# A change to a kernel

A Trainium2 kernel in Tile. Each change is traced through the code before it is run; then its result is given, and at the end why.

## The inputs

From the reference program:

~~~python
D_MODEL = 1024
BATCH = 1
SEQ = 1024
DEPTH = 2
HEAD_DIM = 64
ROPE_THETA = 10000.0
EPS = 1e-6
N_MIXERS = 2
DIL_GROUPS = ((128, 1), (512, 4), (2048, 16))
N_DIL_GROUPS = len(DIL_GROUPS)
DIL_HEADS = D_MODEL // HEAD_DIM
DIL_WIDTH = DIL_HEADS * HEAD_DIM
DIL_IN = 3 * N_DIL_GROUPS * DIL_WIDTH + DIL_WIDTH
DIFF_HEADS = D_MODEL // HEAD_DIM // 2
DIFF_QK_DIM = HEAD_DIM
DIFF_V_DIM = 2 * HEAD_DIM
DIFF_WIDTH = DIFF_HEADS * DIFF_V_DIM
DIFF_QK_WIDTH = 2 * DIFF_HEADS * DIFF_QK_DIM
DIFF_IN = 2 * DIFF_QK_WIDTH + 2 * DIFF_WIDTH
Q_BLOCK = 128
N_DIL_LAYERS = (DEPTH + 1) // 2
N_DIFF_LAYERS = DEPTH // 2
kernel_name = "hybrid_dilated_diff_attention_trunk"
_drawn_inputs = setup_inputs
def setup_inputs(seed: int = 0) -> dict:
    key = jax.random.key(seed)
    ks = jax.random.split(key, 12)
    f32 = jnp.float32
    x = jax.random.normal(ks[0], (BATCH, SEQ, D_MODEL), f32)
    norm_pre = 1.0 + 0.05 * jax.random.normal(ks[1], (DEPTH, D_MODEL), f32)
    norm_post = 1.0 + 0.05 * jax.random.normal(ks[2], (DEPTH, D_MODEL), f32)
    dil_w_in = jax.random.normal(ks[3], (N_DIL_LAYERS, D_MODEL, DIL_IN), f32) * D_MODEL ** -0.5
    dil_w_out = jax.random.normal(ks[4], (N_DIL_LAYERS, DIL_WIDTH, D_MODEL), f32) * DIL_WIDTH ** -0.5
    diff_w_in = jax.random.normal(ks[5], (N_DIFF_LAYERS, D_MODEL, DIFF_IN), f32) * D_MODEL ** -0.5
    diff_w_out = jax.random.normal(ks[6], (N_DIFF_LAYERS, DIFF_WIDTH, D_MODEL), f32) * DIFF_WIDTH ** -0.5
    diff_lambda_q1 = 0.1 * jax.random.normal(ks[7], (N_DIFF_LAYERS, DIFF_QK_DIM), f32)
    diff_lambda_k1 = 0.1 * jax.random.normal(ks[8], (N_DIFF_LAYERS, DIFF_QK_DIM), f32)
    diff_lambda_q2 = 0.1 * jax.random.normal(ks[9], (N_DIFF_LAYERS, DIFF_QK_DIM), f32)
    diff_lambda_k2 = 0.1 * jax.random.normal(ks[10], (N_DIFF_LAYERS, DIFF_QK_DIM), f32)
    diff_subln = 1.0 + 0.05 * jax.random.normal(ks[11], (N_DIFF_LAYERS, DIFF_V_DIM), f32)
    return {"x": x, "norm_pre": norm_pre, "norm_post": norm_post,
            "dil_w_in": dil_w_in, "dil_w_out": dil_w_out,
            "diff_w_in": diff_w_in, "diff_w_out": diff_w_out,
            "diff_lambda_q1": diff_lambda_q1, "diff_lambda_k1": diff_lambda_k1,
            "diff_lambda_q2": diff_lambda_q2, "diff_lambda_k2": diff_lambda_k2,
            "diff_subln": diff_subln}
def setup_inputs(seed=0):
    import zlib
    import numpy as np
    out = dict(_drawn_inputs(seed))
    spreads = {}
    factors = {'diff_lambda_q2': 23.962,
     'diff_lambda_k2': 46.168,
     'diff_lambda_q1': 8.0,
     'diff_lambda_k1': 8.0}
    for name, (base, spread) in spreads.items():
        noise = np.random.default_rng([zlib.crc32(name.encode()), seed]).standard_normal(out[name].shape)
        drawn = base * np.exp(spread * noise) if base else spread * noise
        out[name] = __import__('jax').numpy.asarray(drawn.astype(out[name].dtype))
    for name, factor in factors.items():
        out[name] = (out[name] * factor).astype(out[name].dtype)
    return out
~~~

## The kernel

This version passes the check below.

~~~python
import math
from contextlib import ExitStack
import numpy as np
import concourse.bass as bass
import concourse.tile as tile
from concourse import mybir
from concourse._compat import with_exitstack
F32 = mybir.dt.float32
F32R = mybir.dt.float32r
AF = mybir.ActivationFunctionType
ALU = mybir.AluOpType
AX = mybir.AxisListType
PSUM = bass.MemoryType.PSUM
DRAM = bass.MemoryType.DRAM
P = 128
T = 1024
D = 1024
KT = D // P
NB = T // P
HD = 64
NG = 3
EPS = 1e-6
FAR = 1.0e30
QSCALE = HD ** -0.5
LAMBDA_INIT = 0.8 - 0.6 * math.exp(-0.3 * 1)
SQ_SHIFT = 2.0 ** -32
SQ_CLAMP = 2.0 ** 72
SQ_LIMIT = 2.0 ** 64
LEAD0, LATE0 = 2.4, 1
LEAD1, LATE1 = 2.4, 2
VALUES_AFTER = {2: 1, 4: 2, 6: 3}
SPAN, LAG, LAG_O, LAG_N, LAG_G = 0.85, 0.3, 0.2, 0.1, 0.15
EARLY = 4
HELD = 2
LAG_T, LAG_P = 3, 5
def tables():
    tok = np.arange(T)
    expo = -np.arange(0, HD, 2, dtype=np.float32) / np.float32(HD)
    freqs = np.power(np.float32(10000.0), expo).astype(np.float32)
    ang = (tok.astype(np.float32)[None, :] * freqs[:, None]).astype(np.float32)
    cos, sin = np.cos(ang).astype(np.float32), np.sin(ang).astype(np.float32)
    sc = np.float32(-QSCALE)
    cos = np.stack([cos * sc, cos * sc, cos, cos], axis=1).reshape(128, T)
    sin = np.stack([sin * sc, sin * sc, sin, sin], axis=1).reshape(128, T)
    def add(ok):
        return np.where(ok, 0.0, FAR).astype(np.float32)
    p = np.arange(128)
    prev = add(p[None, :] >= p[:, None])
    cur = add(p[None, :] <= p[:, None])
    pair = add((p[None, :] <= p[:, None]) & ((p[None, :] - p[:, None]) % 2 == 0))
    zero = np.zeros((128, 512), np.float32)
    return {
        "cos": np.ascontiguousarray(cos),
        "sin": np.ascontiguousarray(sin),
        "masks": np.ascontiguousarray(np.concatenate([prev, cur, pair], axis=1)),
        "maskd": np.ascontiguousarray(np.concatenate([zero, cur], axis=1)),
        "ident": np.eye(128, dtype=np.float32),
    }
def laid_out(dil, diff):
    def c(t, *axes):
        return np.ascontiguousarray(t.transpose(axes))
    qk0 = dil[:, : 6 * D].reshape(KT, P, 2, NG, 8, 2, 2, 32)
    v0 = dil[:, 6 * D : 9 * D].reshape(KT, P, NG, 2, 512)
    g0 = dil[:, 9 * D :].reshape(KT, P, 8, P)
    qk1 = diff[:, : 2 * D].reshape(KT, P, 2, 8, 2, 2, 32)
    v1 = diff[:, 2 * D : 3 * D].reshape(KT, P, 4, 256)
    g1 = diff[:, 3 * D :].reshape(KT, P, 8, P)
    return {
        "dil_qk": c(qk0, 4, 3, 6, 1, 0, 7, 2, 5).reshape(8 * NG, 2, P, KT, P),
        "dil_v": c(v0, 2, 3, 1, 0, 4),
        "dil_g": c(g0, 2, 1, 0, 3),
        "diff_qk": c(qk1, 3, 5, 1, 0, 6, 2, 4).reshape(8, 2, P, KT, P),
        "diff_v": c(v1, 2, 1, 0, 3),
        "diff_g": c(g1, 2, 1, 0, 3),
    }
@with_exitstack
def trunk(ctx: ExitStack, tc: tile.TileContext, a: dict, out: bass.AP):
    nc = tc.nc
    ctx.enter_context(tc.manual_schedule(engines={mybir.EngineType.PE}))
    x_v = a["x"][0].rearrange("(n p) c -> n p c", p=P)
    out_v = out[0].rearrange("(n p) c -> n p c", p=P)
    dram = ctx.enter_context(tc.tile_pool(name="dram", bufs=1, space=DRAM))
    v0_d = dram.tile([NG, T, 16, P], F32, name="v0_d")
    v1_d = dram.tile([8, NB, P, 2 * P], F32, name="v1_d")
    st_d = dram.tile([16, NG, 2, T], F32, name="st_d")
    wt_d = dram.tile([16, NG, T], F32, name="wt_d")
    y_d = [dram.tile([KT, 2, P, T], F32, name=f"y_d{l}") for l in range(2)]
    sil_d = [dram.tile([KT, P, T], F32, name=f"sil_d{l}") for l in range(2)]
    qk_d = dram.tile([32, 2, 2, 2, 2, 32, T], F32, name="qk_d")
    h1_d = dram.tile([NB, P, D], F32, name="h1_d")
    keep = ctx.enter_context(tc.tile_pool(name="keep", bufs=1))
    wp = ctx.enter_context(tc.tile_pool(name="wp", bufs=3))
    ps = ctx.enter_context(tc.tile_pool(name="ps", bufs=2, space=PSUM))
    XH = keep.tile([P, KT, T], F32R, name="XH")
    XL = keep.tile([P, KT, T], F32R, name="XL")
    ident = keep.tile([P, P], F32, name="ident")
    nc.sync.dma_start(ident, a["ident"])
    half_neg = keep.tile([P, 4], F32, name="half_neg")
    nc.vector.memset(half_neg, -0.5)
    def low(eng, o, full, hi):
        return eng.tensor_tensor(o, full, hi.bitcast(F32), ALU.subtract)
    turn = [0]
    def alt():
        turn[0] += 1
        return nc.vector if turn[0] % 2 else nc.gpsimd
    def rstd(pool, ss, scale, tag):
        v = pool.tile([P, 1], F32, tag=tag + "v", name="v")
        r = pool.tile([P, 1], F32, tag=tag + "r", name="r")
        nc.vector.tensor_scalar(v, ss, scale, EPS, ALU.mult, ALU.add)
        nc.gpsimd.tensor_tensor(r, v, half_neg[:, 0:1], ALU.pow)
        return r
    def normed(pool, rows, g_b, bufs=None):
        ss = pool.tile([P, 1], F32, tag="ss", name="ss")
        xn = pool.tile([P, D], F32, tag="xn", name="xn", bufs=bufs)
        nc.scalar.activation(xn, rows, AF.Square, accum_out=ss)
        r = rstd(pool, ss, 1.0 / D, "pre")
        nc.vector.scalar_tensor_tensor(xn, rows, r, g_b, ALU.mult, ALU.mult)
        return xn
    def to_xt(xn, n, tag):
        for c in range(2):
            pt = ps.tile([P, 512], F32, tag=tag, name="pt_x")
            for j in range(4):
                kt = 4 * c + j
                nc.tensor.transpose(
                    out=pt[:, ts(j)], in_=xn[:, ts(kt)], identity=ident
                )
            src = pt.rearrange("p (j q) -> p j q", j=4)
            hi = XH[:, 4 * c : 4 * c + 4, ts(n)]
            nc.scalar.copy(hi, src)
            low(nc.vector, XL[:, 4 * c : 4 * c + 4, ts(n)], src, hi)
    def exp_table():
        tc.keep_in_program_order(nc.scalar.preload_act_table_set("exp_and_others"))
    def ts(j, w=P):
        return slice(j * w, (j + 1) * w)
    def bcast_row(pool, src, tag):
        t = pool.tile([P, D], F32, tag=tag, name=tag, bufs=1)
        nc.sync.dma_start(t, src.partition_broadcast(P))
        return t
    def raw_tile(shape):
        return wp.tile(shape, F32, tag="raw", name="raw", bufs=2)
    def w_tiles(shape):
        return (
            wp.tile(shape, F32R, tag="wh", name="wh"),
            wp.tile(shape, F32R, tag="wl", name="wl"),
        )
    def split(wh, wl, raw, eng=None):
        nc.scalar.copy(wh, raw)
        low(eng or alt(), wl, raw, wh)
    def load(w, shape, raw=None):
        raw = raw or raw_tile(shape)
        nc.sync.dma_start(raw, w)
        return raw
    def v_weights(pool, tags, w, n, step, eng, raw=lambda: None):
        parts = []
        for c in range(0, KT, 4):
            wh, wl = (pool.tile([P, 4, n], F32R, tag=t, name=t) for t in tags)
            for k in range(0, 4, step):
                split(wh[:, k : k + step], wl[:, k : k + step],
                      load(w[:, c + k : c + k + step, :], [P, step, n], raw()), eng)
            parts.append((wh, wl))
            yield 0
        yield parts
    def v_block(parts, n, b, o, first, last):
        k = 0
        for c in range(2):
            for j in range(4):
                wh, wl = (t[:, j, :] for t in parts[c])
                xh, xl = (t[:, 4 * c + j, ts(b)] for t in (XH, XL))
                for l, r_ in ((xh, wh), (xh, wl), (xl, wh)):
                    nc.tensor.matmul(o, lhsT=l, rhs=r_, start=first and k == 0,
                                     stop=last and k == 3 * KT - 1, skip_group_check=True)
                    k += 1
                    yield n
    latest = {}
    written = set()
    def qk_unit(pool, unit, w, sub=1, on_pool=False):
        tiles = []
        for half in range(2):
            wh, wl = w_tiles([P, KT, P])
            split(wh, wl, load(w[half], [P, KT, P]), None if on_pool else nc.gpsimd)
            tiles.append((wh, wl))
        r = [pool.tile([P, T], F32, tag="r", name="r", bufs=3 - on_pool) for _ in range(2)]
        for c in range(2):
            tok = ts(c, 512)
            pp = []
            for half in range(2):
                o = ps.tile([P, 512], F32, tag="pj", name="pqk")
                yield from project(o, *tiles[half], tok)
                pp.append(o)
            nat = (lambda t: t) if sub == 1 else (lambda t: t.rearrange("p (a r) -> p a r", r=sub))
            put = lambda t: t.rearrange("p (r c a) -> p c a r", r=sub, c=2)[:, c]
            if sub == 1:
                put = lambda t: t[:, tok]
            x, eng = pp, nc.vector
            if on_pool:
                x, eng = [pool.tile([P, 512], F32, tag="x", name="x") for _ in range(2)], nc.gpsimd
                for i in range(2):
                    nc.scalar.copy(x[i], pp[i])
            t1, t2, t3, t4 = (
                pool.tile([P, 512], F32, tag="t", name="t", bufs=3 - on_pool) if i < 2 or not on_pool
                else x[i - 2] for i in range(4))
            eng.tensor_mul(t1, x[0], cos[:, tok])
            eng.tensor_mul(t3, x[0], sin[:, tok])
            eng.tensor_mul(t2, x[1], sin[:, tok])
            nc.gpsimd.tensor_sub(put(r[0]), nat(t1), nat(t2))
            eng.tensor_mul(t4, x[1], cos[:, tok])
            latest[nc.gpsimd] = nc.gpsimd.tensor_add(put(r[1]), nat(t4), nat(t3)).ins
        written.add(unit)
        for e in range(2):
            rh = pool.tile([P, T], F32R, tag="rh", name="rh")
            nc.scalar.copy(rh, r[e])
            eng = nc.vector if on_pool or unit in (22, 23) else nc.gpsimd
            latest[eng] = low(eng, r[e].bitcast(F32R), r[e], rh).ins
            for i, t in enumerate((rh.bitcast(F32), r[e])):
                nc.sync.dma_start(qk_d[unit, :, :, i, e].rearrange("s h f t -> f (s h) t"), t)
    def heads_in(pool, unit, h):
        qh, ql, ka = (pool.tile([P, T], F32R, tag=t, name=t) for t in ("qh", "ql", "ka"))
        for t, e in ((qh, 0), (ql, 1)):
            for i in range(2):
                nc.sync.dma_start(
                    t[64 * i : 64 * i + 64].bitcast(F32), qk_d[unit, 0, h, e].rearrange("e f t -> (e f) t"))
        nc.sync.dma_start(ka.bitcast(F32), qk_d[unit, 1, h].rearrange("l e f t -> (l e f) t"))
        return qh, ql, ka
    def project(o, wh, wl, tok):
        for kt in range(KT):
            for k, (l, r_) in enumerate(((wh, XH), (wh, XL), (wl, XH))):
                nc.tensor.matmul(o, lhsT=l[:, kt, :], rhs=r_[:, kt, tok],
                                 start=kt == 0 and k == 0, stop=kt == KT - 1 and k == 2)
                yield 512
    def gate_units(pool, layer, w, fs, eng=None, prepare=None):
        for f in fs:
            wh, wl = w_tiles([P, KT, P])
            split(wh, wl, load(w[f], [P, KT, P]), eng)
            if prepare and f == fs[-1]:
                prepare()
            for c in range(2):
                o = ps.tile([P, 512], F32, tag="pj", name="pg")
                yield from project(o, wh, wl, ts(c, 512))
                if prepare and f == fs[-1]:
                    load_early(layer, c)
                yield f, c, o
    def gates(pool, layer, w, fs):
        for v in gate_units(pool, layer, w, fs, nc.vector):
            if type(v) is tuple:
                f, c, o = v
                s = pool.tile([P, 512], F32, tag="sil", name="sil", bufs=2)
                nc.scalar.activation(s, o, AF.Silu)
                nc.sync.dma_start(sil_d[layer][f, :, ts(c, 512)], s)
                written.add(("gate", layer, f))
            else:
                yield v
    def late_gates(pool, layer, w, fs, prepare):
        s = pool.tile([P, len(fs), T], F32, tag="r", name="sil", bufs=3 - layer)
        for v in gate_units(pool, layer, w, fs, None, prepare):
            if type(v) is tuple:
                f, c, o = v
                nc.scalar.copy(s[:, f - fs[0], ts(c, 512)], o)
            else:
                yield v
        nc.scalar.activation(s[:, : len(fs)], s[:, : len(fs)], AF.Silu)
        for i, f in enumerate(fs):
            nc.sync.dma_start(sil_d[layer][f], s[:, i])
            written.add(("gate", layer, f))
    def run(gen):
        for _ in gen:
            pass
    class Filler:
        UNIT = 2 * KT * 6 * 512
        def __init__(self, gen, units, end, lead, values, gates):
            self.gen, self.spent, self.end = gen, 0, end
            self.units, self.lead = units, lead
            self.first = lead * self.UNIT
            self.main = units * self.UNIT + values * KT * NB * 3 * 256
            self.late = (gates * KT * 6 + EARLY * (NB - HELD) * 6) * 512
        def step(self):
            cost = next(self.gen, -1)
            if cost == -1:
                self.gen = None
            else:
                self.spent += cost or 0
            return cost
        def at(self, done):
            turn = self.units - self.lead
            goal = self.first + min(done / turn, 1.0) * (self.main - self.first)
            if done > turn:
                goal += (done - turn) / (self.end - turn) * self.late
            while self.gen is not None and self.spent < goal:
                if self.step() is None:
                    return
        def until(self, what):
            while what not in written:
                self.step()
        def rest(self):
            while self.gen is not None:
                self.step()
    r_bufs = {}
    stored = set()
    def put_y(layer, kt, c, y, hi, eng=None):
        tok = ts(c, 512)
        if kt == KT - 1:
            nc.scalar.copy(XH[:, kt, tok], y)
            low(nc.vector, XL[:, kt, tok], y, XH[:, kt, tok])
            return
        hi = hi.bitcast(F32R)
        if eng is None:
            nc.scalar.copy(hi, y)
        else:
            eng.tensor_copy(hi, y)
        low(eng or nc.vector, y.bitcast(F32R), y, hi)
        for e, part in enumerate((hi.bitcast(F32), y)):
            nc.sync.dma_start(y_d[layer][kt, e, :, tok], part)
        if c:
            stored.add((layer, kt))
    def out_block(n, banks, kt, wh, wl, first, last):
        for c in range(2):
            for k, (l, r_) in enumerate(((XH, wh), (XH, wl), (XL, wh))):
                nc.tensor.matmul(
                    banks[c], lhsT=l[:, kt, ts(n)], rhs=r_[:, ts(c, 512)],
                    start=first and k == 0, stop=last and k == 2,
                )
                yield 512
    def out_banks(n):
        return [ps.tile([P, 512], F32, tag=("pj", "s", "u")[n % 3], name="po") for _ in range(2)]
    def load_y(layer, kt):
        for e, x in enumerate((XH, XL)):
            nc.sync.dma_start(x[:, kt, :].bitcast(F32), y_d[layer][kt, e])
    def load_early(layer, c):
        for b in (2 * c, 2 * c + 1):
            for e, x in enumerate((XH, XL)):
                nc.sync.dma_start(
                    x[:, :EARLY, ts(b, 256)].bitcast(F32),
                    y_d[layer][:EARLY, e, :, ts(b, 256)].rearrange("k p t -> p k t"))
    def partial(n):
        return [x[:, :EARLY, ts(n)].bitcast(F32) for x in (XH, XL)]
    def quarters(t):
        return t.rearrange("p (j q) -> p j q", j=EARLY)
    def out_weights(pool, w, kt):
        tags = {2: ("rh", "rh"), 4: ("qh", "ql"), 5: ("r", "r"), 6: ("ka", "ka")}
        if kt in tags:
            tiles = [pool.tile([P, D], F32 if t == "r" else F32R, tag=t, name="ow", bufs=2 if t != "r" else r_bufs[pool])
                     for t in tags[kt]]
            tiles = [t.bitcast(F32R) for t in tiles] if kt == 5 else tiles
        else:
            tiles = w_tiles([P, D])
        raw = raw_tile([P, D])
        nc.sync.dma_start(raw, w[ts(kt), :])
        split(*tiles, raw)
        return tiles
    def out_early(pool, layer, w, ws):
        ws[EARLY - 1] = out_weights(pool, w, EARLY - 1)
        for n in range(NB):
            if n == NB - HELD:
                while ("heads", layer) not in written:
                    yield None
                for kt in range(EARLY, KT - 1):
                    ws[kt] = out_weights(pool, w, kt)
            parts = []
            for c in range(2):
                bank = ps.tile([P, 512], F32, tag="pj", name="pe")
                for kt in range(EARLY):
                    wh, wl = ws[kt]
                    for k, (l, r_) in enumerate(((XH, wh), (XH, wl), (XL, wh))):
                        nc.tensor.matmul(
                            bank, lhsT=l[:, kt, ts(n)], rhs=r_[:, ts(c, 512)],
                            start=kt == 0 and k == 0, stop=kt == EARLY - 1 and k == 2)
                        yield 512
                t = pool.tile([P, 512], F32, tag="t", name="part", bufs=3 - layer)
                nc.scalar.copy(t, bank)
                parts.append(t)
            for o, t in zip(partial(n), parts):
                nc.sync.dma_start(o, quarters(t))
        ws[KT - 1] = out_weights(pool, w, KT - 1)
        banks = ws["banks"] = out_banks(0)
        for kt in range(EARLY, KT - 1):
            while (layer, kt) not in stored:
                yield None
            load_y(layer, kt)
            yield from out_block(0, banks, kt, *ws[kt], kt == EARLY, False)
    def out_rest(held, finish, early=None):
        later, bs = [], {0: held["banks"]}
        def start(n):
            bs[n] = out_banks(n)
            for kt in range(EARLY, KT - 1):
                run(out_block(n, bs[n], kt, *held[kt], kt == EARLY, False))
        for n in (1, 2):
            start(n)
        for n in range(NB):
            if n > 2:
                start(n)
            run(out_block(n, bs[n], KT - 1, *held[KT - 1], False, True))
            later.append(finish(n, *bs.pop(n)))
            if n == 4 and early:
                early()
            if n >= 4:
                f = later.pop(0)
                if f is not None:
                    f()
        return later
    def post_norm(pool, n, p0, p1, g_b, res, eng):
        s2 = pool.tile([P, 2], F32, tag="s2", name="s2")
        ss = pool.tile([P, 1], F32, tag="pss", name="pss")
        t = pool.tile([P, D], F32, tag="pn", name="pn")
        q = pool.tile([P, D], F32, tag="pq", name="pq")
        for c, (p_, part) in enumerate(zip((p0, p1), partial(n))):
            nc.vector.tensor_add(quarters(t[:, ts(c, 512)]), quarters(p_), part)
            nc.scalar.activation(q[:, ts(c, 512)], t[:, ts(c, 512)], AF.Square, accum_out=s2[:, c : c + 1])
        nc.vector.tensor_add(ss, s2[:, 0:1], s2[:, 1:2])
        r = rstd(pool, ss, 1.0 / D, "post")
        nc.vector.scalar_tensor_tensor(t, t, r, g_b, ALU.mult, ALU.mult)
        eng.tensor_add(res, t, res)
        return res
    SUB = (1, 4, 8)
    def by_residue(t, sub):
        return t.rearrange("p (a r) -> p r a", r=sub)
    with tc.tile_pool(name="v0", bufs=3) as vp:
        def values0(g, u, **kw):
            for parts in v_weights(vp, ("vwh", "vwl"), a["dil_v"][g, u], 512, 2, nc.vector, **kw):
                if parts == 0:
                    yield 0
            for b in range(NB):
                pv = ps.tile([P, 512], F32, tag="pj", name="pv")
                yield from v_block(parts, 512, b, pv, True, True)
                vs = vp.tile([P, 8, 2, HD], F32R, tag="v", name="vs")
                src = pv.rearrange("p (h f) -> p h f", h=8)
                nc.scalar.copy(vs[:, :, 0, :], src)
                low(nc.vector, vs[:, :, 1, :], src, vs[:, :, 0, :])
                nc.sync.dma_start(
                    v0_d[g, ts(b), 8 * u : 8 * u + 8, :], vs.rearrange("p h e f -> p h (e f)").bitcast(F32))
        with tc.tile_pool(name="start", bufs=2, side="right") as sp:
            blocks, g_b = [], None
            v = values0(0, 0, raw=lambda: sp.tile([P, 2, 512], F32, tag="raw", name="raw", bufs=4))
            for n in range(NB):
                xb = sp.tile([P, D], F32, tag="xb", name="xb", bufs=4)
                nc.sync.dma_start(xb, x_v[n])
                blocks.append(xb)
                if n == 0:
                    g_b = bcast_row(sp, a["norm_pre"][0], "g_b")
                    next(v)
                    next(v)
            for n in range(NB):
                to_xt(normed(sp, blocks[n], g_b), n, "pt")
                for _ in range(24):
                    next(v)
            run(v)
        run(values0(0, 1))
        run(gates(vp, 0, a["dil_g"], range(8 - LATE0)))
        for g in (1, 2):
            for u in range(2):
                run(values0(g, u))
    turn_p = ctx.enter_context(tc.tile_pool(name="turn", bufs=1, side="right"))
    cos = turn_p.tile([P, T], F32, name="cos")
    sin = turn_p.tile([P, T], F32, name="sin")
    nc.sync.dma_start(cos, a["cos"])
    nc.sync.dma_start(sin, a["sin"])
    exp_table()
    ep_stack = ctx.enter_context(ExitStack())
    ep = ep_stack.enter_context(tc.tile_pool(name="early0", bufs=2, side="right"))
    r_bufs[ep] = 3
    with tc.tile_pool(name="l0", bufs=2) as lp:
        masks = lp.tile([P, 384], F32, tag="masks", name="masks", bufs=1)
        nc.sync.dma_start(masks, a["masks"])
        mask = [masks[:, 0:256], masks[:, 0:256], masks[:, 256:384]]
        class Head:
            def __init__(self, pr, g, h):
                self.pr, self.g, self.h = pr, g, h
                self.pb, self.pt, self.parts = {}, {}, {}
            def load(self):
                self.fin = heads_in(ep, NG * self.pr + self.g, self.h)
                self.vt = lp.tile([P, NB, P], F32R, tag="v", name="vt")
                v = v0_d[self.g, :, 2 * self.pr + self.h, :]
                if self.g == 1:
                    o = self.vt.rearrange("k (r j) c -> k r j c", r=4).bitcast(F32)
                    v = v.rearrange("(j k r) c -> k r j c", j=2, r=4)
                    for j in range(2):
                        nc.sync.dma_start(o[:, :, j], v[:, :, j])
                else:
                    v = v.rearrange("(b k) c -> k b c" if self.g == 0 else "(k b) c -> k b c", b=NB)
                    nc.sync.dma_start(self.vt.bitcast(F32), v)
            def column(self, b):
                return 4 * (b % 2) + b // 2 if self.g == 1 else b
            def keys(self, b):
                alone = self.g == 2 or (b == 0 if self.g == 0 else b % 2 == 0)
                return (b, 1) if alone else (b - 1, 2)
            def scores(self, c):
                qh, ql, ka = self.fin
                st = self.st
                sc = ps.tile([P, 512], F32, tag="s", name="sc")
                pm = lp.tile([P, 512], F32, tag="pm", name="pm", bufs=4)
                cost = 0
                jobs = []
                for b in (2 * c, 2 * c + 1):
                    k0, nk = self.keys(b)
                    w_ = nk * P
                    cols = slice(256 * (b % 2), 256 * (b % 2) + w_)
                    kv = ka[:, k0 * P : k0 * P + w_]
                    for k, q in enumerate((qh, ql)):
                        nc.tensor.matmul(sc[:, cols], lhsT=q[:, ts(b)], rhs=kv, start=k == 0, stop=k == 1)
                        cost += 256
                    for i in range(nk):
                        self.pb[b, k0 + i] = pm[:, cols.start + i * P : cols.start + (i + 1) * P]
                    jobs.append((cols, w_, self.column(b)))
                for cols, w_, j in jobs:
                    m = mask[self.g]
                    nc.vector.tensor_tensor_reduce(
                        pm[:, cols], sc[:, cols], m[:, m.shape[1] - w_ :], 1.0, 3.0e38,
                        ALU.add, ALU.min, st[:, 0, j : j + 1])
                    nc.scalar.activation(
                        pm[:, cols], pm[:, cols], AF.Exp, bias=st[:, 0, j : j + 1],
                        scale=-1.0, accum_out=st[:, 1, j : j + 1])
                return cost
            def transposes(self, c):
                tp = ps.tile([P, 512], F32, tag="pt", name="tp")
                n = 0
                for kb in (2 * c, 2 * c + 1):
                    for b in (kb, kb + 1):
                        if (b, kb) in self.pb:
                            self.pt[kb, b] = n
                            nc.tensor.transpose(out=tp[:, ts(n)], in_=self.pb.pop((b, kb)), identity=ident)
                            n += 1
                w_ = n * P
                pp = lp.tile([P, 2, 512], F32R, tag="pp", name="pp")
                nc.scalar.copy(pp[:, 0, :w_], tp[:, :w_])
                low(nc.vector, pp[:, 1, :w_], tp[:, :w_], pp[:, 0, :w_])
                self.parts[c] = pp
            def product(self, c):
                if self.g == 2:
                    self.alone(c)
                    return
                if c == 0:
                    self.up = [None, None]
                for kb in (2 * c, 2 * c + 1):
                    for half in range(2):
                        qs = [b for b in range(4 * half, 4 * half + 4) if (kb, b) in self.pt]
                        if not qs:
                            continue
                        first = self.up[half] is None
                        if first:
                            self.up[half] = ps.tile([P, 512], F32, tag="u", name="up")
                        at = self.pt[kb, qs[0]]
                        for e in range(2):
                            nc.tensor.matmul(
                                self.up[half][:, (qs[0] - 4 * half) * P : (qs[-1] + 1 - 4 * half) * P],
                                lhsT=self.vt[:, kb, :], rhs=self.parts[c][:, e, at * P : (at + len(qs)) * P],
                                start=first, stop=False, skip_group_check=True)
                            first = False
                if c % 2:
                    self.store(c // 2)
            def alone(self, c):
                up = ps.tile([P, 512], F32, tag="u", name="up")
                for j in range(2):
                    nc.tensor.matmul(
                        up[:, ts(j, 256)], lhsT=self.vt[:, 2 * c + j, :], rhs=self.parts[c][:, :, ts(j)],
                        start=True, stop=True)
                parts = up.rearrange("p (j e q) -> p j e q", j=2, e=2)
                us_ = lp.tile([P, 2, P], F32, tag="us", name="us_")
                ul = lp.tile([HD, 512], F32, tag="ul", name="ul", bufs=1)
                ul = ul[:, :256].rearrange("p (j q) -> p j q", j=2)
                nc.scalar.copy(us_, parts[:, :, 0, :])
                nc.vector.tensor_add(us_, us_, parts[:, :, 1, :])
                nc.scalar.copy(ul, us_[HD:])
                uo = self.u[HD * self.h : HD * self.h + HD, :]
                nc.gpsimd.tensor_add(by_residue(uo, SUB[2])[:, 2 * c : 2 * c + 2, :], us_[:HD], ul)
            def store(self, half):
                up, g = self.up[half], self.g
                ul = lp.tile([HD, 512], F32, tag="ul", name="ul", bufs=1)
                nc.scalar.copy(ul, up[HD:, :])
                uo = self.u[HD * self.h : HD * self.h + HD, :]
                n_ = SUB[g] // 2
                v = uo[:, ts(half, 512)] if g == 0 else by_residue(uo, SUB[g])[:, n_ * half : n_ * (half + 1), :]
                o3 = (lambda t: t) if g == 0 else (lambda t: t.rearrange("p (r a) -> p r a", r=n_))
                nc.vector.tensor_add(v, o3(up[:HD, :]), o3(ul))
        def put_stats(pr, g, st):
            if g == 0:
                tp = ps.tile([P, 512], F32, tag="pt", name="tps")
                nc.tensor.transpose(out=tp[:32, :P], in_=st.rearrange("p h e b -> p (h e b)"), identity=ident)
                sr = lp.tile([32, P], F32, tag="sr", name="sr", bufs=1)
                nc.vector.tensor_copy(sr, tp[:32, :P])
            for h in range(2):
                for e in range(2):
                    row = st_d[2 * pr + h, g, e]
                    if g == 0:
                        nc.sync.dma_start(
                            row.rearrange("(b q) -> b q", b=8), sr[16 * h + 8 * e : 16 * h + 8 * e + 8, :])
                    elif g == 1:
                        nc.sync.dma_start(
                            row.rearrange("(f q r) -> q f r", f=2, r=4),
                            st[:, h, e, :].rearrange("p (f r) -> p f r", f=2))
                    else:
                        nc.sync.dma_start(row.rearrange("(q r) -> q r", r=8), st[:, h, e, :])
        def joint(pr):
            s = lp.tile([P, NG, 2, 16], F32, tag="js", name="js", bufs=1)
            for h in range(2):
                nc.sync.dma_start(
                    s[64 * h : 64 * h + 64],
                    st_d[2 * pr + h].rearrange("g e (p i) -> p g e i", i=16))
            m, den = s[:, :, 0, :], s[:, :, 1, :]
            mx = lp.tile([P, 16], F32, tag="jm", name="jm", bufs=1)
            e = lp.tile([P, NG, 16], F32, tag="je", name="je", bufs=1)
            nc.vector.tensor_tensor(mx, m[:, 0, :], m[:, 1, :], ALU.min)
            nc.vector.tensor_tensor(mx, mx, m[:, 2, :], ALU.min)
            for g in range(NG):
                nc.vector.tensor_sub(e[:, g, :], mx, m[:, g, :])
            nc.scalar.activation(e, e, AF.Exp)
            nc.vector.tensor_mul(den, den, e)
            nc.vector.tensor_add(mx, den[:, 0, :], den[:, 1, :])
            nc.vector.tensor_add(mx, mx, den[:, 2, :])
            nc.vector.reciprocal(mx, mx)
            for g in range(NG):
                nc.vector.tensor_mul(e[:, g, :], e[:, g, :], mx)
            for h in range(2):
                nc.sync.dma_start(
                    wt_d[2 * pr + h].rearrange("g (p i) -> p g i", i=16), e[64 * h : 64 * h + 64])
        def combine(pr, us):
            fill.until(("gate", 0, pr))
            eng = nc.vector if pr == 7 else nc.gpsimd
            full = {}
            if pr == 7:
                for g, tag in ((0, "v"), (2, "v"), (1, "pp")):
                    full[g] = lp.tile([P, T], F32R, tag=tag, name="wb").bitcast(F32)
                    for h in range(2):
                        nc.sync.dma_start(full[g][64 * h : 64 * h + 64], wt_d[2 * pr + h, g].partition_broadcast(64))
            for c in range(2):
                tok = ts(c, 512)
                y = us[2][:, tok]
                wb = {g: full[g][:, tok] for g in full}
                for g in (0, 2, 1):
                    if full:
                        continue
                    wb[g] = lp.tile([P, 512], F32, tag="wb", name="wb", bufs=3)
                    for h in range(2):
                        nc.sync.dma_start(
                            wb[g][64 * h : 64 * h + 64], wt_d[2 * pr + h, g, tok].partition_broadcast(64))
                yield
                with tc.issue_after(latest[nc.gpsimd]):
                    for g in (0, 2, 1):
                        eng.tensor_mul(us[g][:, tok], us[g][:, tok], wb[g])
                        if g:
                            eng.tensor_add(y, y, us[1 if g == 1 else 0][:, tok])
                    sil = lp.tile([P, 512], F32, tag="wb", name="sil_in", bufs=3)
                    nc.sync.dma_start(sil, sil_d[0][pr, :, tok])
                    eng.tensor_mul(y, y, sil)
                    put_y(0, pr, c, y, us[1][:, tok], eng)
        units = [(pr, g) for pr in range(8) for g in range(NG)]
        def filler0():
            for i, (pr, g) in enumerate(units):
                yield from qk_unit(ep, i, a["dil_qk"][i], SUB[g])
            def prepare():
                for kt in range(EARLY - 1):
                    held[kt] = out_weights(ep, a["dil_w_out"][0], kt)
            yield from late_gates(ep, 0, a["dil_g"], range(8 - LATE0, 8), prepare)
            nc.sync.dma_start(cos, a["norm_post"][0].partition_broadcast(P))
            nc.sync.dma_start(sin, a["norm_pre"][1].partition_broadcast(P))
            yield from out_early(ep, 0, a["dil_w_out"][0], held)
        heads = [Head(pr, g, h) for pr, g in units for h in range(2)]
        us, stats, due = {}, {}, {}
        held = {}
        fill = Filler(filler0(), len(units), len(units) + LAG_P / 8, LEAD0, 0, LATE0)
        fill.at(0)
        heads[0].load()
        nst = 4 * len(heads)
        for i in range(nst + LAG_P):
            if i < nst:
                hd, c = heads[i // 4], i % 4
                if c == 0 and hd.h == 0:
                    stats[hd.pr, hd.g] = lp.tile([P, 2, 2, NB], F32, tag="st", name="st")
                    us[hd.pr, hd.g] = lp.tile([P, T], F32, tag="u", name="u", bufs=4)
                if c == 0:
                    hd.st, hd.u = stats[hd.pr, hd.g][:, hd.h], us[hd.pr, hd.g]
                if c == 1 and i // 4 + 1 < len(heads):
                    nxt = heads[i // 4 + 1]
                    fill.until(NG * nxt.pr + nxt.g)
                    nxt.load()
                hd.scores(c)
                if i == nst - 1:
                    written.add(("heads", 0))
                fill.at((3 * i + 1) / 24)
                if c == 3 and hd.h == 1 and hd.g == NG - 1:
                    put_stats(hd.pr, hd.g, stats.pop((hd.pr, hd.g)))
                    joint(hd.pr)
            if 0 <= i - LAG_T < nst:
                hd, c = heads[(i - LAG_T) // 4], (i - LAG_T) % 4
                hd.transposes(c)
                fill.at((3 * i + 2) / 24)
                if c == 3 and hd.h == 1 and hd.g < NG - 1:
                    put_stats(hd.pr, hd.g, stats.pop((hd.pr, hd.g)))
            if 0 <= i - LAG_P < nst:
                hd, c = heads[(i - LAG_P) // 4], (i - LAG_P) % 4
                hd.product(c)
                fill.at((3 * i + 3) / 24)
                if c == 3 and hd.h == 1 and hd.g == NG - 1:
                    job = combine(hd.pr, [us.pop((hd.pr, g)) for g in range(NG)])
                    next(job)
                    for later in (2, 4):
                        due[i + later] = job
            if i in due:
                next(due.pop(i), None)
        for i in sorted(due):
            next(due[i], None)
        fill.rest()
    with tc.tile_pool(name="o0", bufs=2, reuse_waits="tile") as op:
        def finish0(n, p0, p1):
            xb = op.tile([P, D], F32, tag="xb", name="xb", bufs=4)
            nc.sync.dma_start(xb, x_v[n])
            h = post_norm(op, n, p0, p1, cos, xb, nc.gpsimd)
            nc.sync.dma_start(h1_d[n], h)
            xn = normed(op, h, sin, 4)
            return lambda: to_xt(xn, n, "pt")
        def values1(pool, v2, **kw):
            for parts in v_weights(wp, ("wh", "wl"), a["diff_v"][v2], 256, 4, nc.vector):
                if parts == 0:
                    yield 0
            for b2 in range(NB // 2):
                pv = ps.tile([P, 512], F32, tag="pj", name="pv")
                for e in range(2):
                    yield from v_block(parts, 256, 2 * b2 + e, pv[:, ts(e, 256)], e == 0, e == 1)
                vs = pool.tile([P, 2, 2, 2, P], F32R, name="vs", **kw)
                src = pv.rearrange("p (b h f) -> p (b h) f", b=2, h=2)
                hi = vs.rearrange("p b h e f -> p (b h) e f")
                nc.scalar.copy(hi[:, :, 0, :], src)
                low(nc.vector, hi[:, :, 1, :], src, hi[:, :, 0, :])
                for e in range(2):
                    nc.sync.dma_start(
                        v1_d[2 * v2 : 2 * v2 + 2, 2 * b2 + e].rearrange("h k c -> k h c"),
                        vs[:, e].rearrange("p h e f -> p h (e f)").bitcast(F32),
                    )
            written.add(("v", v2))
        v = values1(op, 0, tag="pq")
        def first_weights():
            next(v)
            next(v)
        last = out_rest(held, finish0, first_weights)
        nc.sync.dma_start(cos, a["cos"])
        nc.sync.dma_start(sin, a["sin"])
        for n, f in zip((48, 48, 48, 0), last):
            for _ in range(n):
                next(v)
            f()
        run(v)
    ep_stack.close()
    with tc.tile_pool(name="v1", bufs=3, reuse_waits="tile") as vp:
        ones = keep.tile([P, 1], F32, name="ones")
        nc.vector.memset(ones, 1.0)
        subln = keep.tile([P, 1], F32, name="subln")
        nc.sync.dma_start(subln, a["diff_subln"][0].rearrange("(d o) -> d o", o=1))
        nc.vector.tensor_scalar_mul(subln, subln, (1.0 - LAMBDA_INIT) * SQ_SHIFT)
        lqk = []
        for nm_ in ("q1", "k1", "q2", "k2"):
            t = vp.tile([P, HD], F32, tag="l" + nm_, name="l" + nm_, bufs=1)
            nc.sync.dma_start(t, a["diff_lambda_" + nm_][0].partition_broadcast(P))
            lqk.append(t)
        lsum = vp.tile([P, 2], F32, tag="lsum", name="lsum", bufs=1)
        for i in range(2):
            nc.vector.tensor_tensor_reduce(
                lqk[2 * i], lqk[2 * i], lqk[2 * i + 1], 1.0, 0.0, ALU.mult, ALU.add, lsum[:, i : i + 1])
        nc.scalar.activation(lsum, lsum, AF.Exp)
        neg_lam = keep.tile([P, 1], F32, name="neg_lam")
        nc.vector.tensor_sub(neg_lam, lsum[:, 0:1], lsum[:, 1:2])
        nc.vector.tensor_scalar(neg_lam, neg_lam, LAMBDA_INIT, -1.0, ALU.add, ALU.mult)
        for v2 in range(1, 4 - len(VALUES_AFTER)):
            run(values1(vp, v2, tag="v"))
        run(gates(vp, 1, a["diff_g"], range(8 - LATE1)))
    exp_table()
    ep = ctx.enter_context(tc.tile_pool(name="early1", bufs=2, side="right"))
    r_bufs[ep] = 2
    with tc.tile_pool(name="l1", bufs=2) as lp:
        md = lp.tile([P, 640], F32, tag="md", name="md", bufs=1)
        nc.sync.dma_start(md, a["maskd"])
        class DiffHead:
            def __init__(self, h):
                self.h = h
                self.sq, self.r = {}, {}
                self.pm, self.pt, self.bank = {}, {}, [None, None]
            def load(self, part):
                fill.until(24 + self.h)
                fill.until(("v", self.h // 2))
                if part == 0:
                    self.den = lp.tile([P, NB], F32, tag="den", name="den")
                    self.fin = []
                self.fin.append(heads_in(ep, 24 + self.h, part))
                if part:
                    self.vt = []
                    for j in range(2):
                        vt = lp.tile([P, 4, 2, P], F32R, tag="v", name="vt", bufs=3)
                        nc.sync.dma_start(
                            vt.bitcast(F32),
                            v1_d[self.h, 4 * j : 4 * j + 4].rearrange("b k (e c) -> k b e c", e=2))
                        self.vt.append(vt)
            def scores(self, i, s):
                wq = (i + 1) * P
                qh, ql, ka = self.fin[s]
                if s == 0:
                    pm = lp.tile([P, wq], F32, tag=f"pm0{i}", name="pm0", bufs=1)
                else:
                    pm = lp.tile([P, T], F32, tag="pm1", name="pm1", bufs=1)
                mx = lp.tile([P, 4], F32, tag=f"mx{s}", name=f"mx{s}")
                den = self.den[:, i : i + 1] if s == 0 else mx[:, 3:4]
                cut = wq - max(256, wq - 512) if wq > 512 else 0
                spans = [(0, cut), (cut, wq)] if cut else [(0, wq)]
                for j, (k0, k1) in enumerate(spans):
                    w_ = k1 - k0
                    sc = ps.tile([P, 512], F32, tag="s", name="sc")
                    for k, q in enumerate((qh, ql)):
                        nc.tensor.matmul(
                            sc[:, :w_], lhsT=q[:, ts(i)], rhs=ka[:, k0:k1], start=k == 0, stop=k == 1)
                    m_ = md[:, 640 - w_ :] if k1 == wq else md[:, :w_]
                    nc.vector.tensor_tensor_reduce(
                        pm[:, k0:k1], sc[:, :w_], m_, 1.0, 3.0e38, ALU.add, ALU.min, mx[:, j : j + 1])
                if cut:
                    nc.vector.tensor_tensor(mx[:, 0:1], mx[:, 0:1], mx[:, 1:2], ALU.min)
                if s == 0:
                    nc.vector.tensor_scalar_add(mx[:, 0:1], mx[:, 0:1], -10 * math.log(2.0))
                nc.scalar.activation(
                    pm[:, :wq], pm[:, :wq], AF.Exp, bias=mx[:, 0:1], scale=-1.0, accum_out=den)
                if self.h == 7 and i == NB - 1 and s:
                    written.add(("heads", 1))
                if s == 0:
                    self.pm[i] = pm
                else:
                    p0, k = self.pm[i], mx[:, 2:3]
                    nc.vector.reciprocal(den, den)
                    nc.vector.scalar_tensor_tensor(
                        k, den, neg_lam, self.den[:, i : i + 1], ALU.mult, ALU.mult)
                    nc.vector.scalar_tensor_tensor(
                        p0[:, :wq], pm[:, :wq], k, p0[:, :wq], ALU.mult, ALU.add)
            def transposes(self, c, k2):
                tp = ps.tile([P, 512], F32, tag="pt", name="tp")
                ph = lp.tile([P, 512], F32R, tag="ph", name="ph")
                pl = lp.tile([P, 512], F32R, tag="pl", name="pl")
                spans, used = [], 0
                for kb in (2 * k2, 2 * k2 + 1):
                    qs = [i for i in (2 * c, 2 * c + 1) if i >= kb]
                    for e, i in enumerate(qs):
                        nc.tensor.transpose(
                            out=tp[:, ts(used + e)], in_=self.pm[i][:, ts(kb)], identity=ident)
                    spans.append((kb, used, len(qs)))
                    used += len(qs)
                w_ = used * P
                nc.scalar.copy(ph[:, :w_], tp[:, :w_])
                low(nc.vector, pl[:, :w_], tp[:, :w_], ph[:, :w_])
                self.pt[c, k2] = (ph, pl, spans)
                return 256 * used
            def product(self, c, k2):
                half = c // 2
                if c % 2 == 0 and k2 == 0:
                    self.bank[half] = ps.tile([P, 512], F32, tag="u", name="ob")
                oc = self.bank[half][:, ts(c % 2, 256)]
                ph, pl, spans = self.pt.pop((c, k2))
                cost = 0
                for kb, at, n in spans:
                    cols = slice(at * P, (at + n) * P)
                    for k, (e, src) in enumerate(((0, ph), (1, ph), (0, pl))):
                        nc.tensor.matmul(
                            oc[:, 256 - n * P :], lhsT=self.vt[kb // 4][:, kb % 4, e, :], rhs=src[:, cols],
                            start=kb == 0 and k == 0, stop=kb == 2 * c + 1 and k == 2,
                            skip_group_check=True)
                        cost += 256
                if c % 2 and k2 == c:
                    self.squares(half)
                return cost
            def squares(self, half):
                os_ = lp.tile([P, 512], F32, tag="os", name="os_")
                sq = lp.tile([P, 512], F32, tag="sq", name="sq")
                nc.scalar.copy(os_, self.bank[half])
                nc.vector.tensor_scalar(sq, os_, SQ_CLAMP, -SQ_CLAMP, ALU.min, ALU.max)
                nc.scalar.activation(sq, sq, AF.Square, scale=SQ_SHIFT)
                self.sq[half] = (os_, sq)
            def norm(self, half):
                sq = self.sq[half][1]
                sm = ps.tile([P, 512], F32, tag="pt", name="sm")
                for j in range(4):
                    nc.tensor.matmul(sm[:, j : j + 1], lhsT=sq[:, ts(j)], rhs=ones, start=True, stop=True)
                d2, v, r = (lp.tile([P, 4], F32, tag=f"n{t}", name=f"n{t}") for t in "dvr")
                den = self.den[:, ts(half, 4)]
                nc.vector.tensor_mul(d2, den, den)
                nc.vector.tensor_scalar_mul(v, d2, EPS * SQ_SHIFT * SQ_SHIFT)
                nc.vector.scalar_tensor_tensor(v, sm[:, 0:4], 1.0 / P, v, ALU.mult, ALU.add)
                nc.vector.scalar_tensor_tensor(d2, d2, SQ_LIMIT, sm[:, 0:4], ALU.mult, ALU.is_gt)
                nc.gpsimd.tensor_tensor(r, v, half_neg, ALU.pow)
                nc.vector.tensor_mul(r, r, d2)
                self.r[half] = r
                return 512
            def gate(self, half):
                fill.until(("gate", 1, self.h))
                (os_, sq), r = self.sq.pop(half), self.r.pop(half)
                rt = ps.tile([P, 512], F32, tag="pt", name="rt")
                for j in range(4):
                    nc.tensor.transpose(
                        out=rt[:, ts(j)], in_=r[:, j : j + 1].to_broadcast([P, P]), identity=ident)
                nc.vector.scalar_tensor_tensor(os_, os_, subln, rt, ALU.mult, ALU.mult)
                sil = lp.tile([P, 512], F32, tag="sil_in", name="sil_in", bufs=1)
                nc.sync.dma_start(sil, sil_d[1][self.h, :, ts(half, 512)])
                nc.gpsimd.tensor_mul(os_, os_, sil)
                put_y(1, self.h, half, os_, sq)
                return 1024
        def filler1():
            for h in range(8):
                yield from qk_unit(ep, 24 + h, a["diff_qk"][h], on_pool=True)
                if h in VALUES_AFTER:
                    yield from values1(ep, VALUES_AFTER[h], tag="r", bufs=2)
            def prepare():
                for kt in range(EARLY - 1):
                    held[kt] = out_weights(ep, a["diff_w_out"][0], kt)
            for f in range(8 - LATE1, 8):
                yield from late_gates(ep, 1, a["diff_g"], (f,), prepare if f == 7 else None)
            nc.sync.dma_start(cos, a["norm_post"][1].partition_broadcast(P))
            yield from out_early(ep, 1, a["diff_w_out"][0], held)
        heads = [DiffHead(h) for h in range(8)]
        held = {}
        fill = Filler(filler1(), len(heads), len(heads), LEAD1, len(VALUES_AFTER), LATE1)
        steps = []
        for hd in heads:
            h = hd.h
            for part in range(2):
                due = h - 1 + SPAN * (NB * (NB - 1) + (part + 0.51) * NB) / 72
                steps.append((due, lambda hd=hd, part=part: hd.load(part)))
            for i in range(NB):
                for s in range(2):
                    due = h + SPAN * (i * (i + 1) + (s + 0.5) * (i + 1)) / 72
                    steps.append((due, lambda hd=hd, i=i, s=s: hd.scores(i, s)))
            for c in range(4):
                start, n = h + LAG + c * (c + 1) / 20, c + 1
                for k2 in range(n):
                    t = start + (k2 + 0.25) / 10
                    steps.append((t, lambda hd=hd, c=c, k2=k2: hd.transposes(c, k2)))
                    steps.append((t + LAG_O, lambda hd=hd, c=c, k2=k2: hd.product(c, k2)))
                if c % 2:
                    t = start + n / 10 + LAG_O
                    steps.append((t + LAG_N, lambda hd=hd, c=c: hd.norm(c // 2)))
                    steps.append((t + LAG_N + LAG_G, lambda hd=hd, c=c: hd.gate(c // 2)))
        steps = sorted(enumerate(steps), key=lambda v: (v[1][0], v[0]))
        end = steps[-1][1][0]
        fill.at(0)
        for _, (due, step) in steps:
            step()
            fill.at(max(due, 0) / end * len(heads))
        fill.rest()
    with tc.tile_pool(name="o1", bufs=2, reuse_waits="tile") as op:
        def finish1(n, p0, p1):
            hb = op.tile([P, D], F32, tag="hb", name="hb", bufs=4)
            nc.sync.dma_start(hb, h1_d[n])
            o = post_norm(op, n, p0, p1, cos, hb, nc.vector)
            nc.sync.dma_start(out_v[n], o)
        out_rest(held, finish1)
_INS = ["x", "norm_pre", "norm_post", "dil_w_out", "diff_w_out",
        "diff_lambda_q1", "diff_lambda_k1", "diff_lambda_q2", "diff_lambda_k2", "diff_subln"]
_OUT = (1, T, D)
def kernel(**inputs):
    import concourse.bacc as bacc
    from concourse.bass_utils import run_bass_kernel_spmd
    nc = bacc.Bacc("TRN2", target_bir_lowering=False, num_devices=1)
    arrays, aps = {}, {}
    host = {n: np.ascontiguousarray(inputs[n]) for n in _INS}
    host.update(laid_out(np.asarray(inputs["dil_w_in"])[0], np.asarray(inputs["diff_w_in"])[0]))
    host.update(tables())
    for name, arr in host.items():
        arrays[f"in_{name}_dram"] = arr
        aps[name] = nc.dram_tensor(
            f"in_{name}_dram", arr.shape, mybir.dt.from_np(arr.dtype), kind="ExternalInput").ap()
    out = nc.dram_tensor("out_0_dram", _OUT, F32, kind="ExternalOutput").ap()
    with tile.TileContext(nc, schedule_with_timeline_sim=True) as tc:
        trunk(tc, aps, out)
    r = run_bass_kernel_spmd(nc, [arrays], core_ids=[0])
    return r.results[0]["out_0_dram"]
~~~

## The check

Each version is built for the chip and then run in the instruction-level simulator with its race detector on. The run must end, and the outputs must be finite and agree with the reference within bounds. A version can fail by a data race, a semaphore race, a deadlock, NaN or inf, wrong values, a read of memory that it has not written, or a refusal by the build. The simulator fills memory that was never written with NaN and refuses most reads of bytes that still belong to an earlier tile. Tile gives a tile its slot at its first write; tiles of one tag take their slots in the order in which the code first writes them, while other ready work may be reordered; a deadlock over slots is found when the kernel is built.

## Change 1, to the kernel above

~~~diff
--- before.py
+++ after.py
@@ -800,8 +800,10 @@
                     w_ = k1 - k0
                     sc = ps.tile([P, 512], F32, tag="s", name="sc")
                     for k, q in enumerate((qh, ql)):
-                        nc.tensor.matmul(
-                            sc[:, :w_], lhsT=q[:, ts(i)], rhs=ka[:, k0:k1], start=k == 0, stop=k == 1)
+                        for z in range(2):
+                            zz = slice(64 * z, 64 * z + 64)
+                            nc.tensor.matmul(
+                                sc[:, :w_], lhsT=q[zz, ts(i)], rhs=ka[zz, k0:k1], start=k == 0 and z == 0, stop=k == 1 and z == 1)
                     m_ = md[:, 640 - w_ :] if k1 == wq else md[:, :w_]
                     nc.vector.tensor_tensor_reduce(
                         pm[:, k0:k1], sc[:, :w_], m_, 1.0, 3.0e38, ALU.add, ALU.min, mx[:, j : j + 1])
~~~

### Trace

1. The diff has one hunk, in `DiffHead.scores`. Each `(q)` matmul of K=128 becomes two of K=64. The new loop is `for z in range(2)` with `zz = slice(64 * z, 64 * z + 64)`, and the operands are `q[zz, ts(i)]` and `ka[zz, k0:k1]`. The flags become `start=k == 0 and z == 0` and `stop=k == 1 and z == 1`. The PSUM target `sc[:, :w_]` (tag "s", two slots of one bank) is unchanged. No tag, tile shape, pool or DMA changes.

2. Shapes, at i=0, s=0: wq=128, `cut`=0, spans [(0,128)]. `q[0:64, 0:128]` as lhsT has K=64, M=128; `ka[0:64, 0:128]` as rhs has K=64, N=128; the output is [128,128]. At i=4: wq=640, cut = 640 − max(256,128) = 384, spans (0,384) and (384,640). At i=7: wq=1024, cut=512, two spans of 512 columns. Every output is at most 512 fp32, one bank. Start partitions 0 and 64 agree between lhsT and rhs, and both are permitted row positions. Legality of the operands closes here.

3. Are the slices written under those names? `heads_in` writes `t[64 * i : 64 * i + 64]` for i=0,1 of qh and ql, and all 128 partitions of `ka` from `"l e f t -> (l e f) t"`. Both halves are covered before the first read, by the same DMAs as before, and these are dependencies that Tile tracks. This closes.

4. Is the arithmetic the same? Rows 0–63 of `ka` hold the high part of k and rows 64–127 the low part; `qh` repeats the high part of q in both halves and `ql` its low part. The old sum over 128 rows equals the sum over z of 64 rows. The sequence of flags is (k0,z0) start, (k0,z1) none, (k1,z0) none, (k1,z1) stop. With the matmuls in order, the first clears the bits of the bank over all four quadrants (M=128) and the other three accumulate. Rounding order moves slightly only. Serial values close as correct.

5. Are the four matmuls in fact serial at the bank? The loop issues, back to back on TensorE:
 - z=0: rows 0–63, row tile starting at 0, writes `sc[:, :w_]`, start;
 - z=1: rows 64–127, row tile starting at 64, writes the same `sc[:, :w_]`;
 - the same pair again for `ql`.
 Before the change each matmul used all 128 rows, so each occupied every row group and successive ones followed each other through the array. Now neighbours use disjoint row groups. The Trainium skill, in its TensorE page, says that the tile's row comes from where lhsT and rhs start in SBUF, and that matmuls in distinct row groups run concurrently, about 4 ns apart in start. A stream of 128 to 512 columns lasts far longer than that, so the two writes overlap.

6. Does anything keep the pair apart? Both target one tile, all 128 output partitions, hence the same bank and the same four quadrants. Within the hunk there is no wait between z=0 and z=1, and none is written by hand. Tile gives two TensorE instructions queue order only, which suffices except across row tiles; its rule is a separate PSUM tile for each row tile. The PSUM page of the Trainium skill states that different row tiles may not access one PSUM bank at the same time, that software must ensure it, and that doing so raises a collision or silently gives wrong sums. It also says matmuls complete in program order, but completion order does not separate the cycles in which the two write. The suspicion therefore stands: an unordered pair on one bank.

7. Is the pair perhaps met only on some paths? The first call, h=0, i=0, s=0, already issues the pair, and every one of the 8×8×2 score calls repeats it; k=0,z=1 against k=1,z=0 is another such pair. `manual_schedule` on PE keeps program order, so nothing is placed between them: the yields of `fill` come only after `scores` returns.

8. Remaining neighbours: `tensor_tensor_reduce` reads `sc` after the fourth matmul through a tracked dependency, and the bank reuse through tag "s" is unaltered. The return value and the filler's costs do not use a count from this loop. Slot order is unchanged, so no deadlock follows. Layer 0's `scores` keeps its full-K matmuls.

9. Weighing: the operands are legal, the bytes are written and the serial sum is right. The one fault is two TensorE writes from row tiles 0 and 64 into one bank with queue order alone, present at every score block. The forecast is a data race reported as a PSUM bank conflict; wrong sums would rank behind it. A residual chance of passing remains if the simulator treats these float32r matmuls as serial.

Verdict before the run: it fails with a data race (chance of passing: 12 in 100).

### Result

The version failed with a data race.

~~~text
PsumBankConflict: PSUM bank conflict (core 0): PE WRITE(sc_13407) and the earlier PE WRITE(sc_13407) both use PSUM bank 4, partitions 0-31, and nothing orders them: the earlier instruction is PE instruction #7072 and engine PE is only synchronized with PE instructions through #7032. PSUM collision: two Tensor Engine matmuls from different row tiles (stationary operands at SBUF partitions 0 and 64, tiling mode 64x128) write the same PSUM bank quadrant (partitions 0-127 and 0-127) without ordering. The PE array runs different row tiles of one tiling mode concurrently; on trn2 this is NRT error 1004 (PSUM_COLLISION) at 4 or more fp32 columns per matmul and silently wrong sums at 1-2 columns.
Prior Instruction I-13408 :  PE Matmult wait:S[DMAHW0_49]>=1728 out=[dt.float32@sc_13407_set:[[512, 128], [1, 128]]] in=[dt.float32r@ka_13387_set:[[1024, 64], [1, 128]], dt.float32r@qh_13385_set:[[1024, 64], [1, 128]]] start_tensor_calc=True stop_tensor_calc=False tile_size=(64, 128) tile_position=(0, 0)  update:S[PE_49]++1
Current Instruction I-13409 :  PE Matmult wait:S[DMAHW6_49]>=1856 out=[dt.float32@sc_13407_set:[[512, 128], [1, 128]]] in=[dt.float32r@ka_13387_set+65536:[[1024, 64], [1, 128]], dt.float32r@qh_13385_set+65536:[[1024, 64], [1, 128]]] start_tensor_calc=False stop_tensor_calc=False tile_size=(64, 128) tile_position=(64, 0)  update:S[PE_49]++1
~~~

## Trying a fix

Steps 5 and 6 found it: I-13408 (rows from 0) and I-13409 (rows from 64) both write `sc_13407`, bank 4, with nothing ordering #7072 after its predecessor. Each row tile needs its own bank; the second "s" slot supplies it, and VectorE must sum the halves.

~~~diff
--- before.py
+++ after.py
@@ -799,13 +799,14 @@
                 for j, (k0, k1) in enumerate(spans):
                     w_ = k1 - k0
-                    sc = ps.tile([P, 512], F32, tag="s", name="sc")
+                    sc = [ps.tile([P, 512], F32, tag="s", name="sc") for _ in range(2)]
                     for k, q in enumerate((qh, ql)):
                         for z in range(2):
                             zz = slice(64 * z, 64 * z + 64)
                             nc.tensor.matmul(
-                                sc[:, :w_], lhsT=q[zz, ts(i)], rhs=ka[zz, k0:k1], start=k == 0 and z == 0, stop=k == 1 and z == 1)
+                                sc[z][:, :w_], lhsT=q[zz, ts(i)], rhs=ka[zz, k0:k1], start=k == 0, stop=k == 1)
                     m_ = md[:, 640 - w_ :] if k1 == wq else md[:, :w_]
+                    nc.vector.tensor_add(pm[:, k0:k1], sc[0][:, :w_], m_)
                     nc.vector.tensor_tensor_reduce(
-                        pm[:, k0:k1], sc[:, :w_], m_, 1.0, 3.0e38, ALU.add, ALU.min, mx[:, j : j + 1])
+                        pm[:, k0:k1], pm[:, k0:k1], sc[1][:, :w_], 1.0, 3.0e38, ALU.add, ALU.min, mx[:, j : j + 1])
                 if cut:
                     nc.vector.tensor_tensor(mx[:, 0:1], mx[:, 0:1], mx[:, 1:2], ALU.min)
~~~

Each bank now receives one row tile, `qh` then `ql`, with its own start and stop, and its next owner waits for the VectorE read. Tag "s" keeps two slots, so PSUM stays at eight banks. Each vector instruction has one PSUM input. Both slots are live in one span, but each is freed by a read that needs no later matmul, so a slot deadlock is unlikely. The extra fp32 rounding and the in-place reduce are small risks. Chance of passing: 90 in 100.

The patched version passed the check.

The pass confirms that one bank per row tile, summed on VectorE, satisfies the check; the patched version was not run on a chip. It cures the fault and keeps the K=64 split. "nothing ordering #7072 after its predecessor" is false: #7072 is the earlier write, and I-13409 is unordered after it. "Each row tile needs its own bank" is stricter than the chip's rule: two row tiles may also use one bank if software orders their writes. Given up: a span takes both "s" slots, so each of the next span's matmuls must wait for this span's read of the bank it takes, and VectorE gains an add.

## Why change 1 failed

The deciding rule is in the message and in the Trainium skill's PSUM page: different row tiles may not access one PSUM bank at the same time, and software must order them. Queue order does not separate row tiles of one tiling mode. Before the change each matmul spanned all 128 rows, so no pair of row tiles existed.

A chip would be harmed too: the Trainium skill measured error 1004 at 4 or more fp32 columns per matmul, and these are at least 128 columns wide.

The trace in hindsight. The forecast was right, and steps 5 and 6 decided it. Step 7's first pair, h=0, i=0, s=0, is likely the reported one, since the printed operands are 128 columns wide, though the message does not name the head. The result settles the doubt left in step 9 on whether the simulator treats the matmuls as serial. The patched version bears the cause out: it still issues neighbouring matmuls from both row tiles, but into separate banks, and passes.

To carry over. When matmuls of one tiling mode take their operands from partition slices that start at different row positions, as when a contraction is split, check whether they write the same PSUM bank and quadrants: doing so on queue order alone is a collision on trn2.
